# A change to a kernel

A Trainium2 kernel in raw Bass. Each change is traced through the code before it is run; then its result is given, and at the end why.

## The inputs

From the reference program:

~~~python
D_MODEL = 1024
BATCH = 1
SEQ = 512
DEPTH = 1
D_SSM = 512
SSM_GROUP = 16
N_SSM_GROUPS = D_SSM // SSM_GROUP
SSM_STATE = 64
D_ATTN = 512
HEAD_DIM = 64
N_HEADS = D_ATTN // HEAD_DIM
D_MIX = D_SSM + D_ATTN
D_IN = D_SSM + 3 * D_ATTN
MOBA_BLOCK = 256
MOBA_TOPK = 3
Q_CHUNK = 32
N_BUCKETS = 32
MAX_DISTANCE = 128
N_MEM = 256
X_HEADS = 4
X_HEAD_DIM = 128
D_X = X_HEADS * X_HEAD_DIM
D_FF = 2816
CONV_W = 3
EPS = 1e-6
NEG = -1e30
kernel_name = 'hybrid_s5_moba_memxattn_convffn'
~~~

The reference program's inputs, by name, type and shape:

~~~text
x: float32 [1, 512, 1024]
mem: float32 [1, 256, 1024]
norm_mix: float32 [1, 1024]
w_in: float32 [1, 1024, 2048]
attn_qn: float32 [1, 64]
attn_kn: float32 [1, 64]
ssm_lam_re: float32 [1, 32, 64]
ssm_lam_im: float32 [1, 32, 64]
ssm_log_step: float32 [1, 32]
ssm_b_re: float32 [1, 32, 64, 16]
ssm_b_im: float32 [1, 32, 64, 16]
ssm_c_re: float32 [1, 32, 16, 64]
ssm_c_im: float32 [1, 32, 16, 64]
ssm_d: float32 [1, 512]
ssm_w_glu: float32 [1, 512, 512]
ssm_b_glu: float32 [1, 512]
gnorm_ssm: float32 [1, 512]
gnorm_attn: float32 [1, 512]
w_out: float32 [1, 1024, 1024]
rel_bias: float32 [32, 8]
norm_xattn: float32 [1, 1024]
norm_mem: float32 [1, 1024]
x_wq: float32 [1, 1024, 512]
x_wkv: float32 [1, 1024, 1024]
x_wo: float32 [1, 512, 1024]
x_qn: float32 [1, 128]
x_kn: float32 [1, 128]
norm_ffn: float32 [1, 1024]
ffn_w_up: float32 [1, 1024, 5632]
ffn_conv_w: float32 [1, 3, 1, 5632]
ffn_conv_b: float32 [1, 5632]
ffn_w_down: float32 [1, 2816, 1024]
~~~

## The kernel

This version passes the check below. Parts that the changes do not touch are left out, as marked.

~~~python
import math
from contextlib import ExitStack
import numpy as np
import concourse.bass as bass
from concourse import mybir
T = 512
TT = T // 128
D = 1024
KD = D // 128
DS = 512
G, CG, NS = 32, 16, 64
GP = G // 2
H, HD = 8, 64
M = 256
MT = M // 128
# ... lines 16 to 21 left out
L = 8
NC = T // L
QG = 8
NQ = G // QG
QP = QG // 2
# ... lines 27 to 30 left out
COL = {}
_at = 0
for _n, _k in GAINS:
    COL[_n] = _at
    _at += _k
NG = _at
U_SSM, U_Q, U_K, U_V, U_MK, U_GLU = 0, 4, 8, 12, 16, 20
U_MV, U_OUT, U_XQ, U_XO, U_UP, U_DOWN = 22, 26, 34, 38, 42, 86
# ... lines 39 to 49 left out
    half = NB // 2
# ... lines 51 to 61 left out
def layer(nc, A, out):
# ... lines 63 to 69 left out
    with ctx:
        def sb(name, shape, dt=f32):
            return ctx.enter_context(nc.sbuf_tensor(name, shape, dt))
        def sem(name):
            return ctx.enter_context(nc.semaphore(name))
        wring = sb("wring", [128, 4, 2, 1024], f32r)
        xs = sb("xs", [128, 2, KD, T], f32r)
# ... lines 77 to 79 left out
        ones = sb("ones", [128, 1])
        lsrow = sb("lsrow", [GP, 2])
        relb = sb("relb", [NB + 1, H])
        gcol = sb("gcol", [128, NG])
        ccol = sb("ccol", [128, 4, 2 * FT])
        lam = sb("lam", [128, 3 * GP + KD])
        sp = sb("sp", [128, 24, GP])
        pw = sb("pw", [128, 2, GP, L + 1])
        nmx = sb("nmx", [128, 48])
        lsum = sb("lsum", [128, 48])
# ... lines 90 to 95 stand in the diff
            v = F[:, at:at + n]
            if len(dims) == 1:
                return v
            names = "abcd"[:len(dims)]
            return v.rearrange(f"p ({' '.join(names)}) -> p {' '.join(names)}",
# ... lines 101 to 106 stand in the diff
        w1p = region(R0 + 2304, 2, 512)
        kt = region(R0 + 3328, QG, 128)
        toep = region(R0 + 4352, QG, 128)
# ... lines 110 to 115 left out
        bmat = region(R0 + 10112, 2, GP, CG)
# ... lines 117 to 133 left out
        qk = region(R1 + 2048, TT, 512)
# ... lines 135 to 138 left out
        vrow = region(R1 + 4096, TT, 512)
        mrow = region(R1 + 4096, 2048)
        R2 = R1 + 6144
# ... lines 142 to 153 stand in the diff
        c_in, b_in, relb_in = sem("c_in"), sem("b_in"), sem("relb_in")
        tab_out, scr_out, bias_in = sem("tab_out"), sem("scr_out"), sem("bias_in")
        su_out, u_in = sem("su_out"), sem("u_in")
        t_in = [sem(f"t_in{q}") for q in range(NQ)]
        sy_out = [sem(f"sy_out{q}") for q in range(NQ)]
        y_in = [sem(f"y_in{q}") for q in range(NQ)]
        h_in, gffn_in = sem("h_in"), sem("gffn_in")
# ... lines 161 to 167 stand in the diff
        unit_used = sem("unit_used")
        bank_full = [sem(f"bank_full{i}") for i in range(8)]
        bank_free = [sem(f"bank_free{i}") for i in range(8)]
        act_hi, act_lo = sem("act_hi"), sem("act_lo")
        sq_done = sem("sq_done")
        ms_ready = sem("ms_ready")
        rs_ready, pow_ready = sem("rs_ready"), sem("pow_ready")
        xn_ready = sem("xn_ready")
# ... lines 176 to 182 stand in the diff
        y2_ready, ysq_ready, ysum_ready = sem("y2_ready"), sem("ysq_ready"), sem("ysum_ready")
        ym_ready = sem("ym_ready")
        logit_ready, pv_done = sem("logit_ready"), sem("pv_done")
        conv_ready, gate_ready = sem("conv_ready"), sem("gate_ready")
        hff_ready, res_ready = sem("hff_ready"), sem("res_ready")
        XO_BANK, W_BANK = (0, 2, 1, 7), (0, 1, 2, 0, 3, 1, 2, 3)
        uses, fills = {}, [0] * 8
        def use(bank, name):
            uses[name] = (bank, fills[bank])
# ... lines 192 to 199 stand in the diff
            for i in range(4):
                use(4 + i, f"m{i}")
            def sa(q):
# ... lines 203 to 260 left out
        def fill(pe, name, r=0):
            bank, n = uses[name]
            if n > 0:
                pe.wait_ge(bank_free[bank], r + n)
            return pb[bank]
        def filled(ins, name):
            ins.then_inc(bank_full[uses[name][0]], 1)
        def read(eng, name, r=0):
            bank, n = uses[name]
            eng.wait_ge(bank_full[bank], r + (n + 1))
            return pb[bank]
        def drained(ins, name):
            ins.then_inc(bank_free[uses[name][0]], 1)
        def after_drain(eng, name, r=0):
            bank, n = uses[name]
            eng.wait_ge(bank_free[bank], r + (n + 1))
# ... lines 277 to 292 left out
        w_in = A["w_in"][0].rearrange("(k p) n -> p k n", p=128)
# ... lines 294 to 336 left out
        def raw_unit(u):
            r = raw[:, u // 2 % 2, :]
            a, b = unit_dims(u)
            if b in (128, 256):
                v = r.rearrange("p (k n) -> p k n", k=a)
                return v[:, :, (u % 2) * b:(u % 2) * b + b]
            return r[:, (u % 2) * 1024:(u % 2) * 1024 + 1024].rearrange("p (k n) -> p k n", k=a)
        def w_unit(u, part):
            a, b = unit_dims(u)
            return wring[:, u % 4, part, :].rearrange("p (k n) -> p k n", k=a)
        def load_chunk(eng, c, r=0):
            if c >= 2:
                eng.wait_ge(hi_done, r * 4 + 2 * (c - 1))
                eng.wait_ge(lo_done, r * 4 + 2 * (c - 1))
            src = chunk_src(c, r)
            eng.dma_start(raw[:, c % 2, :].rearrange("p (k n) -> p k n", k=src.shape[1]), src)\
               .then_inc(raw_in[c % 2], 16)
        def unit_gain(u):
            if U_OA <= u < U_XQ:
                return COL["gnorm_attn"] + 2 * ((u - U_OA) % 2)
            if U_XQ <= u < U_XO:
# ... lines 358 to 364 stand in the diff
            if g is None:
                ins = nc.scalar.activation(w_unit(u, 0), raw_unit(u), ACT.Copy)
            else:
                for k in range(2):
                    ins = nc.scalar.activation(w_unit(u, 0)[:, k, :], raw_unit(u)[:, k, :], ACT.Copy,
                                               scale=gcol[:, g + k:g + k + 1])
            ins.then_inc(hi_done, 1)
        def split_lo(dve, u, r=0):
            dve.wait_ge(hi_done, r * 4 + (u + 1))
            g = unit_gain(u)
            if g is None:
                ins = nc.vector.tensor_tensor(w_unit(u, 1), raw_unit(u), w_unit(u, 0).bitcast(f32), ALU.subtract)
            else:
                for k in range(2):
                    ins = nc.vector.scalar_tensor_tensor(
                        out=w_unit(u, 1)[:, k, :], in0=raw_unit(u)[:, k, :], scalar=gcol[:, g + k:g + k + 1],
                        in1=w_unit(u, 0)[:, k, :].bitcast(f32), op0=ALU.mult, op1=ALU.subtract)
            ins.then_inc(lo_done, 1)
# ... lines 383 to 387 left out
        def mm3(ps, lh, ll, rh, rl_, first, last):
            nc.tensor.matmul(ps, lh, rh, start=first, stop=False)
            nc.tensor.matmul(ps, lh, rl_, start=False, stop=False)
            return nc.tensor.matmul(ps, ll, rh, start=False, stop=last)
# ... lines 392 to 395 left out
        EVC, at = {}, 0
# ... lines 397 to 401 left out
        rs = sb("rs", [128, at])
        rt = sb("rt", [128, 2, 32])
        def ev(t, name):
# ... lines 405 to 411 stand in the diff
        def row_square(act, event, t, row):
            if n_sq[0] > 0:
                act.wait_ge(sq_done, n_sq[0])
            n_sq[0] += 1
            c = EVC[event] + t
            to = {"x": junk, "me": junk, "ya": junk_ya}.get(event[0:2], junk_late)
            nc.scalar.activation(to[:, 0:row.shape[1]], row, ACT.Square, accum_out=sq[:, c:c + 1])\
                .then_inc(sq_done, 1)
# ... lines 420 to 428 stand in the diff
                    sync.dma_start(craw[:, i, :, half * NS:(half + 1) * NS],
                                   A[part][0].rearrange("(a g) c n -> (g c) a n", a=4)).then_inc(c_in, 16)
            sync.dma_start(relb[0:NB, :], A["rel_bias"]).then_inc(relb_in, 16)
            sync.dma_start(qk[0:NB + 1, 3, 0:384], A["buckets"]).then_inc(relb_in, 16)
            n_gain = 0
            for name, k in GAINS:
                r = COL[name]
                src = A[name][0]
# ... lines 437 to 441 left out
                else:
                    sync.dma_start(grow[r:r + k, :], src.rearrange("(a n) -> a n", n=128)).then_inc(gain_in, 16)
# ... lines 444 to 463 left out
            def t_load(q):
# ... lines 465 to 470 left out
                for d in range(L):
                    sync.dma_start(toep[d * CG:(d + 1) * CG, :, (L - 1 - d) * CG:],
                                   kt[0:CG, :, 0:(d + 1) * CG]).then_inc(t_in[q], 16)
            def y_back(q):
# ... lines 475 to 480 left out
                for g in range(QG):
                    sync.dma_start(yst[g * CG:(g + 1) * CG, :].rearrange("p (j k) -> p j k", j=L), v[g])\
                        .then_inc(y_in[q], 16)
# ... lines 484 to 508 stand in the diff
                           ap=[[H * 384 - 1, 128], [384, H], [1, 256]])
            sync.dma_start(bias[:, :, 256:512], skew).then_inc(bias_in, 16)
            y_back(3)
            load_chunk(sync, 11)
            sync.wait_ge(zz_ready, NQ)
            for t in range(TT):
                sync.dma_start(hres[:, t, :], A["x"][0, t * 128:(t + 1) * 128, :]).then_inc(h_in, 16)
            for c in range(12, U_UP // 2):
                load_chunk(sync, c)
                if c == U_XQ // 2 + 1:
                    sync.wait_ge(logit_ready, TT * H)
                    sync.dma_start(gffn, A["norm_ffn"].to_broadcast([128, D])).then_inc(gffn_in, 16)
# ... lines 521 to 534 left out
        def _(pool):
            n_step = [0]
            def link(ins):
                n_step[0] += 1
                ins.then_inc(pool_step, 1)
                pool.wait_ge(pool_step, n_step[0])
            def mul(o, a, b):
                return nc.gpsimd.tensor_tensor(o, a, b, ALU.mult)
# ... lines 543 to 549 left out
            nc.gpsimd.memset(gq[:, :], 0.0).then_inc(gq_zero, 1)
            link(nc.gpsimd.memset(ident[:, :], 0.0))
            nc.gpsimd.affine_select(out=ident[:, :], in_=ident[:, :], compare_op=ALU.not_equal,
                                    fill=1.0, base=0, pattern=[[-1, 128]], channel_multiplier=1)\
# ... lines 554 to 562 stand in the diff
                return t[:, 0:n].rearrange(f"p ({' '.join(names)}) -> p {' '.join(names)}",
                                           **{k: d for k, d in zip(names, dims)})
            def powers(tab, top):
                m = 1
                while m < top:
                    k = min(m, top - m)
                    t1, t2 = view(ptmp[:, 0, :], GP, k), view(ptmp[:, 1, :], GP, k)
                    b = [tab[:, i, :, m:m + 1].to_broadcast([128, GP, k]) for i in range(2)]
# ... lines 571 to 577 stand in the diff
            link(cmul(bb[:, 0], bb[:, 1], fb[0], fb[1], bmat[:, 0], bmat[:, 1], t1, t2))
            powers(pw, L)
            def quarter(q):
# ... lines 581 to 584 left out
                shape = [128, QP, L, CG]
# ... lines 586 to 596 left out
                shape = [128, QP, L + 1, CG]
# ... lines 598 to 603 left out
                link(mul(t2, c_im, p[1]))
                link(nc.gpsimd.tensor_tensor(o[0], t1, t2, ALU.subtract))
                mul(t1, nc_re, p[1])
# ... lines 607 to 616 stand in the diff
            after_drain(pool, "v3")
            for q in range(NQ):
# ... lines 619 to 622 left out
            for i in range(EVN["mk"], len(EV)):
# ... lines 624 to 632 left out
                nc.gpsimd.tensor_tensor(ev(rs, name), ev(ms, name), mhalf[:, 0:w], ALU.pow).then_inc(pow_ready, 1)
        @block.scalar
        def _(act):
            n_step = [0]
            def link(ins):
                n_step[0] += 1
                ins.then_inc(act_step, 1)
                act.wait_ge(act_step, n_step[0])
            def A_(o, i, f, **k):
                return nc.scalar.activation(o, i, f, **k)
            def inv_root(name):
                act.wait_ge(ms_ready, EVN[name] + 1)
                if EVN[name] > 0:
                    act.wait_ge(rs_ready, EVN[name])
# ... lines 647 to 683 stand in the diff
            act.wait_ge(gq_zero, 1)
            after_drain(act, "par")
            for b in range(2):
                rows = slice(b * HD, (b + 1) * HD)
                c = COL["attn_qn"]
                A_(gq[rows, b:b + 1], gcol[rows, c:c + 1], ACT.Copy, scale=HD ** -0.5).then_inc(gq_ready, 1)
            for i, name in enumerate(("cr", "cm")):
                p = read(act, name)
                for half in range(2):
                    rows = slice(half * NS, (half + 1) * NS)
                    src = p[rows, :].rearrange("p (a b c) -> p a b c", b=2, c=CG)[:, :, half, :]
                    ins = A_(cmat[rows, i], src, ACT.Copy)
                    if i == 0:
                        ins = A_(cmat[rows, 2], src, ACT.Copy, scale=-1.0)
# ... lines 698 to 710 stand in the diff
                    c = COL["norm_mem"] + 2 * i + j
                    A_(bs[:, 0, i * 512 + j * M:i * 512 + (j + 1) * M], p[:, j * M:(j + 1) * M], ACT.Copy,
                       scale=gcol[:, c:c + 1]).then_inc(act_hi, 1)
            def evac(name, dst, src=lambda p: p[:, :]):
                drained(A_(dst, src(read(act, name)), ACT.Copy), name)
# ... lines 716 to 721 stand in the diff
                for b, n in enumerate("ab"):
                    evac(f"k{n}{q}", kt[0:CG].rearrange("p (a b) n -> p a b n", b=2)[:, :, b, :],
                         lambda p: p[0:CG, :].rearrange("p (a n) -> p a n", a=QP))
            def y_out(q):
                if q >= 1:
                    act.wait_ge(sy_out[q - 1], 16)
                for b, n in enumerate("eo"):
                    drained(A_(yb.rearrange("p (a b k) -> p a b k", b=2, k=NC)[:, :, b, :],
                               read(act, f"y{n}{q}")[:, 0:QP * NC].rearrange("p (a k) -> p a k", a=QP), ACT.Copy),
                            f"y{n}{q}")
# ... lines 732 to 764 stand in the diff
                act.wait_ge(zz_ready, q + 1)
                A_(uT[:, q, :], uT[:, q, :], ACT.Gelu_apprx_tanh).then_inc(gelu_ready, 1)
# ... lines 767 to 770 left out
            def tile_hi(name, dst):
                A_(dst, read(act, name)[:, :].rearrange("p (a n) -> p a n", a=4), ACT.Copy).then_inc(act_hi, 1)
# ... lines 773 to 916 left out
        def _(dve):
            n_step, n_hi = [0], [0]
            def link(ins):
                n_step[0] += 1
                ins.then_inc(dve_step, 1)
                dve.wait_ge(dve_step, n_step[0])
            V = nc.vector
            def tt(o, a, b, op):
                return V.tensor_tensor(o, a, b, op)
            def ts(o, a, s1, s2, o1, o2):
                return V.tensor_scalar(o, a, s1, s2, o1, o2)
            def stt(o, a, s1, b, o1, o2):
                return V.scalar_tensor_tensor(out=o, in0=a, scalar=s1, in1=b, op0=o1, op1=o2)
            def lo_of(src, hi, lo, g=1.0):
                n_hi[0] += 1
                dve.wait_ge(act_hi, n_hi[0])
                return stt(lo, src, g, hi.bitcast(f32), ALU.mult, ALU.subtract)
# ... lines 934 to 951 left out
            def scale_rows(name, dst, src, tiles):
                for t in range(tiles):
                    c = EVC[name] + t
                    V.tensor_scalar_mul(dst[:, t, :], src[:, t, :], rs[:, c:c + 1]).then_inc(xn_ready, 1)
# ... lines 956 to 964 stand in the diff
            def head_rows(name, src, tiles, heads, width):
                root(name)
                for t in tiles:
                    c = EVC[name] + (t - tiles[0]) * heads
                    v = src[:, t, :].rearrange("p (h n) -> p h n", h=heads)
# ... lines 970 to 975 stand in the diff
                          lsrow[:, :].unsqueeze(2).to_broadcast([GP, 2, NS])).then_inc(step_row, 1)
            p = read(dve, "lam")
            drained(V.tensor_copy(lam[:, :], p[:, 0:3 * GP + KD]), "lam")
            after_drain(dve, "lam")
# ... lines 980 to 984 left out
            MAGIC = 12582912.0
# ... lines 986 to 992 left out
            link(stt(c(7), c(12), -C2, c(7), ALU.mult, ALU.add))
            link(stt(c(7), c(12), -C3, c(7), ALU.mult, ALU.add))
            link(ts(c(7), c(7), TOP, -TOP, ALU.min, ALU.max))
# ... lines 996 to 1042 stand in the diff
            by_step = lambda a: a.rearrange("p (k i) -> p i k", i=L)
            def u_evac(m):
                p = read(dve, f"u{m}")
# ... lines 1046 to 1064 stand in the diff
                for j in range(2):
                    cc = COL["norm_mem"] + 2 * i + j
# ... lines 1067 to 1076 stand in the diff
                else:
                    dve.wait_ge(z_ready, q)
                if q >= 1:
                    read(dve, f"yo{q - 1}")
                vr = read(dve, f"vr{q}")[:, 0:QP * NC].rearrange("p (g k) -> p g k", g=QP)
# ... lines 1082 to 1086 left out
                drained(tt(t[3], vr, si, ALU.mult), f"vr{q}")
                tt(t[1], vi, si, ALU.mult)
                drained(tt(t[2], vi, co, ALU.mult), f"vi{q}")
                after_drain(dve, f"vr{q}")
# ... lines 1091 to 1103 left out
                tt(zi, t[2], t[3], ALU.add).then_inc(z_ready, 1)
            def skip_in(q):
                dve.wait_ge(y_in[q], 16 * QG)
                g = gcol[:, COL["ssm_d"] + q:COL["ssm_d"] + q + 1]
                stt(uT[:, q, :], uT[:, q, :], g, yst, ALU.mult, ALU.add).then_inc(zz_ready, 1)
            def transposed(pre, dst, gain, scale, tiles=range(TT)):
                for t in tiles:
                    p = read(dve, f"{pre}{t}")
                    drained(ts(dst[:, :, t * 128:(t + 1) * 128], p[:, :].rearrange("p (a b) -> p a b", a=4),
# ... lines 1113 to 1147 stand in the diff
            split_lo(dve, 19)
            dve.wait_ge(far_zero, 1)
            dve.wait_ge(bias_in, 16)
            def normalise(bank, l0, heads, width, t):
                p = read(dve, bank)
                link(V.reciprocal(rl[:, 0:heads], lsum[:, l0:l0 + heads]))
                drained(tt(yrow[:, t, :].rearrange("p (h n) -> p h n", h=heads),
# ... lines 1155 to 1157 left out
            def tile_lo(name, hi, lo, last=True):
                ins = lo_of(read(dve, name)[:, :].rearrange("p (a n) -> p a n", a=4), hi, lo)
                drained(ins, name)
            def ya_lo(t):
                at = slice(t * 128, (t + 1) * 128)
# ... lines 1163 to 1362 left out
        def _(pe):
            def mm(o, l, r, start=True, stop=True):
                return nc.tensor.matmul(o, l, r, start=start, stop=stop)
            def tr(o, i):
                return nc.tensor.transpose(o, i, ident[0:i.shape[0], 0:i.shape[0]])
# ... lines 1368 to 1372 left out
            def cols_unit(u, kts, xhi, bank_names):
                pe.wait_ge(lo_done, u + 1)
                wh, wl = w_unit(u, 0), w_unit(u, 1)
                for i, name in enumerate(bank_names):
                    p = fill(pe, name)
                    for k in range(kts):
                        at = slice(i * 128, (i + 1) * 128)
# ... lines 1380 to 1397 left out
            m_tile = lambda part, k, t: bs[:, part, k * M + t * 128:k * M + (t + 1) * 128]
            o_tile = lambda part, k, t: bs[:, part, k * 512 + t * 128:k * 512 + (t + 1) * 128]
            names = lambda pre, n: [f"{pre}{t}" for t in range(n)]
# ... lines 1401 to 1426 stand in the diff
                p = fill(pe, name)
                for t in range(TT):
# ... lines 1429 to 1435 stand in the diff
            pe.wait_ge(conv_in, 16 * 4)
            p = fill(pe, "par")
            tr(p[:, 0:NG], grow[:, :])
# ... lines 1439 to 1450 left out
            def transposes(pre, count, base, src, tiles=TT):
                pe.wait_ge(xn_ready, base)
                for d in range(count):
                    p = fill(pe, f"{pre}{d}")
# ... lines 1455 to 1461 stand in the diff
                pe.wait_ge(w1p_ready, q + 1)
                for i, n in enumerate("ri"):
                    p = fill(pe, f"w1{n}{q}")
                    for g in range(QP):
                        last = tr(p[:, g * 128:(g + 1) * 128], w1p[:, i, g * 128:(g + 1) * 128])
                    filled(last, f"w1{n}{q}")
                pe.wait_ge(ca_ready, q + 1)
                p = [fill(pe, f"k{n}{q}") for n in "ab"]
                for a in range(QP):
                    at = slice(a * (L + 1) * CG, a * (L + 1) * CG + L * CG)
                    for part in range(2):
                        for b in range(2):
                            rows = slice(b * NS, (b + 1) * NS)
                            last = mm(p[b][0:CG, a * 128:(a + 1) * 128], bb[rows, part, q * QP + a, :],
                                      ca[rows, q % 2, part, at], part == 0, part == 1)
                            if a == QP - 1 and part == 1:
                                filled(last, f"k{'ab'[b]}{q}")
# ... lines 1479 to 1490 left out
            def outputs(q):
# ... lines 1492 to 1494 left out
                for a in range(QP):
# ... lines 1496 to 1498 left out
                    at = slice((a * (L + 1) + 1) * CG, (a + 1) * (L + 1) * CG)
# ... lines 1500 to 1799 left out
~~~

## The check

Each version is built for the chip and then run in the instruction-level simulator with its race detector on. The run must end, and the outputs must be finite and agree with the reference within bounds. A version can fail by a data race, a semaphore race, a deadlock, NaN or inf, wrong values, a read of memory that it has not written, or a refusal by the build. The simulator fills memory that was never written with NaN and refuses most reads of bytes that still belong to an earlier tile.

## Change 1, to the kernel above

~~~diff
--- before.py
+++ after.py
@@ -90,6 +90,8 @@
         rl = sb("rl", [128, 16])
         gq = sb("gq", [128, 2])
         qz_odd = sb("qz_odd", [128, 4, T])
+        kidx = sb("kidx", [128, NC])
+        quart = sb("quart", [128, 1])
         F = sb("F", [128, 4096 + 12416 + 2048 + 2048 + 2048 + 4096])
         def region(at, *dims):
             n = int(np.prod(dims))
@@ -101,6 +103,7 @@
                                **{k: d for k, d in zip(names, dims)})
         ph = region(0, 2, GP, NC)
         w1 = region(2048, 2, 2, 512)
+        w1_turns = region(2048, 2, GP, NC)
         bias = region(0, H, 512)
         R0 = 4096
         ca = region(R0, 2, 2, QP * (L + 1) * CG)
@@ -142,12 +145,14 @@
         qT = region(R2, 4, T)
         qz = [qT, qz_odd]
         kT = region(R2 + 2048, 4, T)
+        head_sq = {"q": qz_odd, "k": kT}
         xr = region(R2, TT, D)
         cv = region(R2, 4, T)
         memr = mrow.rearrange("p (t d) -> p t d", t=MT)
         ccol_flat = ccol[:, :, :].rearrange("p a b -> p (a b)")
         pb = [ctx.enter_context(nc.psum_tensor(f"pb{i}", [128, 512], f32)) for i in range(8)]
         raw_in = [sem("raw_in0"), sem("raw_in1")]
+        first_in = sem("first_in")
         x_in = [sem(f"x_in{t}") for t in range(TT)]
         mem_in, conv_in = sem("mem_in"), sem("conv_in")
         par_in, gain_in = sem("par_in"), sem("gain_in")
@@ -161,7 +166,7 @@
         out_done = sem("out_done")
         ident_ok, zero_ok, ones_ok = sem("ident_ok"), sem("zero_ok"), sem("ones_ok")
         half_ok, far_zero = sem("half_ok"), sem("far_zero")
-        gq_zero, gq_ready, qz_even = sem("gq_zero"), sem("gq_ready"), sem("qz_even")
+        gq_zero, gq_ready = sem("gq_zero"), sem("gq_ready")
         step_row, relb_ok = sem("step_row"), sem("relb_ok")
         dve_step, act_step, pool_step = sem("dve_step"), sem("act_step"), sem("pool_step")
         hi_done, lo_done = sem("hi_done"), sem("lo_done")
@@ -176,7 +181,7 @@
         xr_ready, x2r_ready = sem("xr_ready"), sem("x2r_ready")
         stp_ready, sa_ready, mag_ready = sem("stp_ready"), sem("sa_ready"), sem("mag_ready")
         ang_ready, sin_ready = sem("ang_ready"), sem("sin_ready")
-        par_ready, ph_ready = sem("par_ready"), sem("ph_ready")
+        den_ready, turn_ready, ph_ready = sem("den_ready"), sem("turn_ready"), sem("ph_ready")
         w1p_ready, ca_ready = sem("w1p_ready"), sem("ca_ready")
         z_ready, zz_ready = sem("z_ready"), sem("zz_ready")
         gelu_ready, glu_in, hb_ready = sem("gelu_ready"), sem("glu_in"), sem("hb_ready")
@@ -192,8 +197,10 @@
             fills[bank] += 1
         def plan():
             use(4, "lam")
-            for d in range(KD):
-                use(d, f"x{d}")
+            for b in range(4):
+                use(b, f"xa{b}")
+            for b in range(4):
+                use(4 + b, f"xc{b}")
             use(4, "xb"); use(5, "par"); use(6, "cr"); use(7, "cm"); use(6, "relb")
             for m in range(4):
                 use(m, f"u{m}")
@@ -358,7 +365,10 @@
                 return COL["norm_xattn"] + 2 * (u - U_XQ)
             return None
         def split_hi(act, u, r=0):
-            act.wait_ge(raw_in[u // 2 % 2], r * 16 + 16 * (u // 4 + 1))
+            if u == 0:
+                act.wait_ge(first_in, 16)
+            else:
+                act.wait_ge(raw_in[u // 2 % 2], r * 16 + 16 * (u // 4 + 1))
             if u >= 4:
                 wait_unit(act, u - 4, r)
             g = unit_gain(u)
@@ -405,7 +415,7 @@
             return t[:, EVC[name]:EVC[name] + EV[EVN[name]][1]]
         junk = qk[:, 0:2, :].rearrange("p a b -> p (a b)")
         junk_ya, junk_late = region(R0 + 11904, 512), region(R1, 1024)
-        sqr_s5, sqr_late = region(R0 + 7936, 512), region(R0 + 7168, 512)
+        sqr_late = region(R0 + 7168, 512)
         mhalf = sb("mhalf", [128, 8])
         hbglu = sb("hbglu", [128, 4])
         n_sq = [0]
@@ -420,9 +430,13 @@
         block = ctx.enter_context(nc.Block())
         @block.sync
         def _(sync):
-            for t in range(TT):
-                sync.dma_start(xr[:, t, :], A["x"][0, t * 128:(t + 1) * 128, :]).then_inc(x_in[t], 16)
-            load_chunk(sync, 0)
+            for half in range(2):
+                for t in (2 * half, 2 * half + 1):
+                    sync.dma_start(xr[:, t, :], A["x"][0, t * 128:(t + 1) * 128, :]).then_inc(x_in[t], 16)
+                sync.dma_start(raw_unit(half), w_in[:, :, 128 * half:128 * half + 128])\
+                    .then_inc(raw_in[0] if half else first_in, 16)
+            for i, part in enumerate(("ssm_b_re", "ssm_b_im")):
+                sync.dma_start(bmat[:, i], A[part][0].rearrange("(a b) n c -> (b n) a c", b=2)).then_inc(b_in, 16)
             load_chunk(sync, 1)
             for i, part in enumerate(("ssm_c_re", "ssm_c_im")):
                 for half in range(2):
@@ -484,25 +498,18 @@
             for q in range(NQ):
                 u_write(q)
             u_read()
-            load_chunk(sync, 4)
-            load_chunk(sync, 5)
             after_drain(sync, "relb")
             sync.dma_start(scr_t.rearrange("(h y) -> h y", h=H), yst[0:H, 0:384]).then_inc(tab_out, 16)
             t_load(0)
-            load_chunk(sync, 6)
             sync.wait_ge(tab_out, 16)
             y_back(0)
             t_load(1)
-            load_chunk(sync, 7)
-            load_chunk(sync, 8)
             y_back(1)
             t_load(2)
-            load_chunk(sync, 9)
             sync.dma_start(scr_b.rearrange("(p n) -> p n", p=128),
                            scr_t.unsqueeze(0).to_broadcast([128, H * 384])).then_inc(scr_out, 16)
             y_back(2)
             t_load(3)
-            load_chunk(sync, 10)
             sync.wait_ge(z_ready, NQ)
             sync.wait_ge(scr_out, 16)
             skew = bass.AP(tensor=scr_b.tensor, offset=127,
@@ -554,9 +561,7 @@
                 .then_inc(ident_ok, 1)
             nc.gpsimd.memset(toep[:, :, :], 0.0).then_inc(zero_ok, 1)
             nc.gpsimd.memset(pw[:, 0, :, 0:1], 1.0)
-            nc.gpsimd.memset(pw[:, 1, :, 0:1], 0.0)
-            nc.gpsimd.memset(ph[:, 0, :, 0:1], 1.0)
-            link(nc.gpsimd.memset(ph[:, 1, :, 0:1], 0.0))
+            link(nc.gpsimd.memset(pw[:, 1, :, 0:1], 0.0))
             def view(t, *dims):
                 n = int(np.prod(dims))
                 names = "abcd"[:len(dims)]
@@ -571,7 +576,24 @@
                     link(cmul(tab[:, 0, :, m + 1:m + 1 + k], tab[:, 1, :, m + 1:m + 1 + k],
                               tab[:, 0, :, 1:1 + k], tab[:, 1, :, 1:1 + k], b[0], b[1], t1, t2))
                     m *= 2
-            pool.wait_ge(par_ready, 1)
+            def sub(o, a, b):
+                return nc.gpsimd.tensor_tensor(o, a, b, ALU.subtract)
+            c = lambda i: sp[:, i, :]
+            ab_re, ab_im, a_im = pw[:, 0, :, 1], pw[:, 1, :, 1], lam[:, GP:2 * GP]
+            pool.wait_ge(ones_ok, 1)
+            pool.wait_ge(den_ready, 1)
+            pool.wait_ge(sin_ready, 1)
+            mul(ab_re, c(5), c(10))
+            link(mul(ab_im, c(5), c(8)))
+            link(sub(c(14), ab_re, ones[:, 0:1].to_broadcast([128, GP])))
+            mul(c(15), c(14), c(11))
+            mul(c(16), ab_im, a_im)
+            mul(c(17), ab_im, c(11))
+            link(mul(c(18), c(14), a_im))
+            nc.gpsimd.tensor_tensor(c(15), c(15), c(16), ALU.add)
+            link(sub(c(17), c(17), c(18)))
+            mul(c(0), c(15), c(12))
+            link(mul(c(1), c(17), c(12)))
             pool.wait_ge(b_in, 32)
             t1, t2 = view(ptmp[:, 0, :], GP, CG), view(ptmp[:, 1, :], GP, CG)
             fb = [sp[:, i, :].unsqueeze(2).to_broadcast([128, GP, CG]) for i in (0, 1)]
@@ -607,10 +629,7 @@
                 link(mul(t2, c_im, p[0]))
                 nc.gpsimd.tensor_tensor(o[1], t1, t2, ALU.subtract).then_inc(ca_ready, 1)
                 pool.wait_ge(ca_ready, q + 1)
-            quarter(0)
-            powers(ph, NC - 1)
-            nc.gpsimd.memset(rt[:, 1, 31:32], 0.0).then_inc(ph_ready, 1)
-            for q in range(1, NQ):
+            for q in range(NQ):
                 quarter(q)
             nc.gpsimd.memset(mhalf[:, :], -0.5).then_inc(half_ok, 1)
             pool.wait_ge(half_ok, 1)
@@ -647,37 +666,41 @@
                 w = EV[EVN[name]][1]
                 link(A_(rt[:, 0, 0:w], ev(ms, name), ACT.Ln))
                 A_(ev(rs, name), rt[:, 0, 0:w], ACT.Exp, scale=-0.5).then_inc(rs_ready, 1)
-            def act_split(name, dst, gain=1.0):
-                A_(dst, read(act, name)[:, :], ACT.Copy, scale=gain).then_inc(act_hi, 1)
-            def x_square(t):
-                act.wait_ge(x_in[t], 16)
-                row_square(act, "x", t, xr[:, t, :])
+            def x_half_hi(half):
+                for d in range(KD):
+                    p = read(act, f"x{'ac'[half]}{d // 2}")
+                    A_(xs[:, 0, d, half * 256:half * 256 + 256], p[:, d % 2 * 256:d % 2 * 256 + 256], ACT.Copy,
+                       scale=lam[:, 3 * GP + d:3 * GP + d + 1]).then_inc(act_hi, 1)
             lam_rows = [A[n][0].rearrange("(a b) n -> a (b n)", b=2) for n in ("ssm_lam_re", "ssm_lam_im")]
             act.dma_start(prow[:, 0, :], lam_rows[0]).then_inc(par_in, 16)
             act.dma_start(prow[:, 1, :], lam_rows[1]).then_inc(par_in, 16)
             act.dma_start(lsrow[:, :], A["ssm_log_step"][0].rearrange("(a b) -> a b", b=2)).then_inc(par_in, 16)
             act.dma_start(nrow[:, :], A["norm_mix"][0].rearrange("(a n) -> a n", n=128)).then_inc(par_in, 16)
-            for i, part in enumerate(("ssm_b_re", "ssm_b_im")):
-                act.dma_start(bmat[:, i], A[part][0].rearrange("(a b) n c -> (b n) a c", b=2)).then_inc(b_in, 16)
             after_drain(act, "lam")
             A_(sp[:, 2, :], lam[:, 2 * GP:3 * GP], ACT.Exp).then_inc(stp_ready, 1)
-            x_square(0)
+            x_half_hi(0)
+            split_hi(act, 0)
             act.wait_ge(sa_ready, 1)
             A_(sp[:, 5, :], sp[:, 3, :], ACT.Exp)
             A_(sp[:, 6, :], sp[:, 3, :], ACT.Exp, scale=float(L)).then_inc(mag_ready, 1)
             act.wait_ge(ang_ready, 1)
             A_(sp[:, 8, :], sp[:, 7, :], ACT.Sin)
             A_(sp[:, 10, :], sp[:, 9, :], ACT.Sin).then_inc(sin_ready, 1)
-            for t in range(1, TT):
-                x_square(t)
-            for d in range(KD):
-                act_split(f"x{d}", xs[:, 0, d, :], lam[:, 3 * GP + d:3 * GP + d + 1])
-                if d == 3:
-                    split_hi(act, 0)
             split_hi(act, 1)
-            inv_root("x")
+            x_half_hi(1)
             split_hi(act, 2)
             split_hi(act, 3)
+            for t in range(TT):
+                act.wait_ge(x_in[t], 16)
+                row_square(act, "x", t, xr[:, t, :])
+            inv_root("x")
+            split_hi(act, U_Q)
+            act.wait_ge(mem_in, 16 * MT)
+            for t in range(MT):
+                row_square(act, "mem", t, memr[:, t, :])
+            act.wait_ge(turn_ready, 1)
+            A_(ph[:, 1], w1_turns[:, 1], ACT.Sin, scale=-2 * math.pi)
+            A_(ph[:, 0], w1_turns[:, 0], ACT.Sin, scale=-2 * math.pi, bias=quart[:, 0:1]).then_inc(ph_ready, 1)
             p = read(act, "par")
             A_(gcol[:, :], p[:, 0:NG], ACT.Copy)
             drained(A_(ccol[:, :, :], p[:, 64:64 + 176].rearrange("p (a b) -> p a b", a=4), ACT.Copy), "par")
@@ -698,13 +721,11 @@
                 drained(ins, name)
             p = read(act, "relb")
             drained(A_(yst[0:H, 0:384], p[0:H, 0:384], ACT.Copy), "relb")
-            after_drain(act, "par")
-            act.wait_ge(mem_in, 16 * MT)
-            for t in range(MT):
-                row_square(act, "mem", t, memr[:, t, :])
             inv_root("mem")
-            for m in range(4):
-                split_hi(act, U_Q + m)
+            split_hi(act, U_Q + 1)
+            split_hi(act, U_Q + 2)
+            load_chunk(act, 4)
+            split_hi(act, U_Q + 3)
             for i in range(4):
                 p = read(act, f"m{i}")
                 for j in range(2):
@@ -716,6 +737,7 @@
             def weights_in(q):
                 if q >= 2:
                     read(act, f"vi{q - 2}")
+                evac(f"w1r{q}", w1[:, q % 2, 0, :])
                 evac(f"w1i{q}", w1[:, q % 2, 1, :])
                 if q >= 1:
                     act.wait_ge(t_in[q - 1], 16 * L)
@@ -732,33 +754,49 @@
             def rows(name, dst):
                 for t in range(TT):
                     c = EVC["x"] + t
-                    drained(A_(dst[:, t, :], read(act, f"{name}{t}")[:, :], ACT.Copy, scale=rs[:, c:c + 1]), f"{name}{t}")
+                    p = read(act, f"{name}{t}")
+                    ins = A_(dst[:, t, :], p[:, :], ACT.Copy, scale=rs[:, c:c + 1])
+                    if name in head_sq:
+                        ins = A_(head_sq[name][:, t, :], p[:, :], ACT.Square, scale=rs[:, c:c + 1])
+                    drained(ins, f"{name}{t}")
+            load_chunk(act, 5)
             split_hi(act, 8)
             split_hi(act, 9)
             weights_in(0)
+            load_chunk(act, 6)
             split_hi(act, 10)
             after_drain(act, "u3")
             rows("q", qk)
             split_hi(act, 11)
             weights_in(1)
             inv_root("q")
+            load_chunk(act, 7)
             split_hi(act, 12)
             y_out(0)
             split_hi(act, 13)
             act.wait_ge(gq_ready, 2)
             for t in range(TT):
-                A_(qz[0][:, :, t * 128:(t + 1) * 128], read(act, f"qt{t}")[:, :].rearrange("p (a b) -> p a b", a=4),
-                   ACT.Copy, scale=gq[:, 0:1]).then_inc(qz_even, 1)
+                p = read(act, f"qt{t}")[:, :].rearrange("p (a b) -> p a b", a=4)
+                at = slice(t * 128, (t + 1) * 128)
+                A_(qz[0][:, :, at], p, ACT.Copy, scale=gq[:, 0:1])
+                drained(A_(qz[1][:, :, at], p, ACT.Copy, scale=gq[:, 1:2]), f"qt{t}")
             weights_in(2)
+            load_chunk(act, 8)
             split_hi(act, 14)
             y_out(1)
             rows("k", qk)
             split_hi(act, 15)
             weights_in(3)
             inv_root("k")
+            load_chunk(act, 9)
             split_hi(act, 16)
             y_out(2)
             split_hi(act, 17)
+            for t in range(TT):
+                c = COL["attn_kn"]
+                drained(A_(kT[:, :, t * 128:(t + 1) * 128], read(act, f"kt{t}")[:, :].rearrange("p (a b) -> p a b", a=4),
+                           ACT.Copy, scale=gcol[:, c:c + 1]), f"kt{t}")
+            load_chunk(act, 10)
             split_hi(act, 18)
             y_out(3)
             def gelu(q):
@@ -956,9 +994,12 @@
             def head_event(name, src, tiles, heads, pre):
                 for t in tiles:
                     after_drain(dve, f"{pre}{t}")
-                    sqr = sqr_s5 if name in "qk" else sqr_late
                     at = t - tiles[0]
-                    link(tt(sqr, src[:, t, :], src[:, t, :], ALU.mult))
+                    if name in head_sq:
+                        sqr = head_sq[name][:, t, :]
+                    else:
+                        sqr = sqr_late
+                        link(tt(sqr, src[:, t, :], src[:, t, :], ALU.mult))
                     c = EVC[name] + at * heads
                     link(V.reduce_sum(sq[:, c:c + heads], sqr.rearrange("p (h n) -> p h n", h=heads), AX.X))
                 mean_sq(name)
@@ -970,6 +1011,10 @@
                     tt(v, v, rs[:, c:c + heads].unsqueeze(2).to_broadcast([128, heads, width]), ALU.mult)\
                         .then_inc(xn_ready, 1)
             V.memset(ones[:, :], 1.0).then_inc(ones_ok, 1)
+            V.memset(quart[:, :], math.pi / 2)
+            dve.wait_ge(ones_ok, 1)
+            one = ones[:, 0:1].to_broadcast([128, NC])
+            V.tensor_tensor_scan(kidx[:, :], one, one, -1.0, ALU.mult, ALU.add)
             V.memset(relb[NB:NB + 1, :], NEG).then_inc(relb_ok, 1)
             dve.wait_ge(par_in, 64)
             V.tensor_copy(prow[:, 2, :].rearrange("p (b n) -> p b n", b=2),
@@ -996,47 +1041,49 @@
             link(V.tensor_scalar_mul(c(13), c(7), -1.0))
             link(tt(c(13), c(13), c(7), ALU.max))
             ts(c(9), c(13), -1.0, math.pi / 2, ALU.mult, ALU.add).then_inc(ang_ready, 1)
-            dve.wait_ge(sin_ready, 1)
-            dve.wait_ge(mag_ready, 1)
-            tt(pw[:, 0, :, 1], c(5), c(10), ALU.mult)
-            tt(pw[:, 1, :, 1], c(5), c(8), ALU.mult)
             tt(c(12), c(11), c(11), ALU.mult)
-            link(tt(c(13), lam[:, GP:2 * GP], lam[:, GP:2 * GP], ALU.mult))
-            link(tt(c(12), c(12), c(13), ALU.add))
-            link(V.reciprocal(c(12), c(12)))
-            link(V.tensor_scalar_add(c(14), pw[:, 0, :, 1], -1.0))
-            tt(c(15), c(14), c(11), ALU.mult)
-            tt(c(16), pw[:, 1, :, 1], lam[:, GP:2 * GP], ALU.mult)
-            tt(c(17), pw[:, 1, :, 1], c(11), ALU.mult)
-            link(tt(c(18), c(14), lam[:, GP:2 * GP], ALU.mult))
-            tt(c(15), c(15), c(16), ALU.add)
-            link(tt(c(17), c(17), c(18), ALU.subtract))
-            tt(c(0), c(15), c(12), ALU.mult)
-            link(tt(c(1), c(17), c(12), ALU.mult))
-            a_, b_ = c(10), c(8)
-            for i in range(3):
-                n0, n1 = (ph[:, 0, :, 1], ph[:, 1, :, 1]) if i == 2 else (c(19 + 2 * i), c(20 + 2 * i))
-                tt(c(14), a_, a_, ALU.mult)
-                tt(c(15), b_, b_, ALU.mult)
-                link(tt(c(16), a_, b_, ALU.mult))
-                tt(n0, c(14), c(15), ALU.subtract)
-                last = V.tensor_scalar_mul(n1, c(16), 2.0)
-                if i < 2:
-                    link(last)
-                else:
-                    last.then_inc(par_ready, 1)
-                a_, b_ = n0, n1
-            for d in range(KD):
-                g = lam[:, 3 * GP + d:3 * GP + d + 1]
-                p = read(dve, f"x{d}")
-                drained(lo_of(p[:, :], xs[:, 0, d, :], xs[:, 1, d, :], g), f"x{d}")
-                if d == 3:
-                    split_lo(dve, 0)
+            link(tt(c(23), lam[:, GP:2 * GP], lam[:, GP:2 * GP], ALU.mult))
+            link(tt(c(12), c(12), c(23), ALU.add))
+            V.reciprocal(c(12), c(12)).then_inc(den_ready, 1)
+            def x_half_lo(half):
+                for d in range(KD):
+                    at = slice(half * 256, half * 256 + 256)
+                    p = read(dve, f"x{'ac'[half]}{d // 2}")
+                    if d % 2 == 0:
+                        dve.wait_ge(act_hi, n_hi[0] + 2)
+                    ins = lo_of(p[:, d % 2 * 256:d % 2 * 256 + 256], xs[:, 0, d, at], xs[:, 1, d, at],
+                                lam[:, 3 * GP + d:3 * GP + d + 1])
+                    if d % 2 == 1:
+                        drained(ins, f"x{'ac'[half]}{d // 2}")
+            def turn_step():
+                link(V.tensor_scalar_mul(c(19), c(7), L / (2 * math.pi)))
+                link(V.tensor_scalar_add(c(20), c(19), MAGIC))
+                link(stt(c(20), c(20), MAGIC, c(19), ALU.subtract, ALU.subtract))
+                link(V.tensor_scalar_add(c(21), c(20), 96.0))
+                link(V.tensor_scalar_sub(c(21), c(21), 96.0))
+                link(tt(c(22), c(20), c(21), ALU.subtract))
+            shape = [128, GP, NC]
+            steps = kidx[:, :].unsqueeze(1).to_broadcast(shape)
+            ta, tb, tc = w1_turns[:, 0], w1_turns[:, 1], ph[:, 0]
+            def turns():
+                tt(ta, c(21).unsqueeze(2).to_broadcast(shape), steps, ALU.mult)
+                link(tt(tb, c(22).unsqueeze(2).to_broadcast(shape), steps, ALU.mult))
+                link(tt(tc, ta, tb, ALU.add))
+                link(V.tensor_scalar_add(tc, tc, MAGIC))
+                link(stt(tc, tc, MAGIC, ta, ALU.subtract, ALU.subtract))
+                link(tt(tb, tb, tc, ALU.subtract))
+                link(ts(tb, tb, 0.4999999, -0.4999999, ALU.min, ALU.max))
+                stt(ta, tb, -1.0, tb, ALU.mult, ALU.max).then_inc(turn_ready, 1)
+            x_half_lo(0)
+            split_lo(dve, 0)
+            turn_step()
             split_lo(dve, 1)
+            x_half_lo(1)
+            split_lo(dve, 2)
+            split_lo(dve, 3)
             dve.wait_ge(sq_done, TT)
             mean_sq("x")
             root("x", xr_ready)
-            split_lo(dve, 2)
             p = read(dve, "xb")
             drained(V.tensor_copy(xbc, p[:, :]), "xb")
             after_drain(dve, "xb")
@@ -1046,19 +1093,21 @@
                 drained(tt(uT[:, m, :].rearrange("p (i k) -> p i k", i=L), by_step(p[:, :]), by_step(xbc), ALU.mult),
                         f"u{m}")
             u_evac(0)
-            split_lo(dve, 3)
             u_evac(1)
-            after_drain(dve, "par")
+            turns()
+            split_lo(dve, U_Q)
             dve.wait_ge(sq_done, TT + MT)
             mean_sq("mem")
+            u_evac(2)
             root("mem")
             scale_rows("mem", memr, memr, MT)
+            split_lo(dve, U_Q + 1)
+            u_evac(3)
+            after_drain(dve, "par")
             b = COL["ssm_b_glu"]
             V.tensor_scalar_mul(hbglu[:, :], gcol[:, b:b + 4], 0.5).then_inc(hb_ready, 1)
-            for m in range(4):
-                split_lo(dve, U_Q + m)
-                if m in (0, 1):
-                    u_evac(2 + m)
+            split_lo(dve, U_Q + 2)
+            split_lo(dve, U_Q + 3)
             for i in range(4):
                 p = read(dve, f"m{i}")
                 dve.wait_ge(act_hi, n_hi[0] + 2)
@@ -1067,10 +1116,6 @@
                     at = slice(i * 512 + j * M, i * 512 + (j + 1) * M)
                     ins = lo_of(p[:, j * M:(j + 1) * M], bs[:, 0, at], bs[:, 1, at], gcol[:, cc:cc + 1])
                 drained(ins, f"m{i}")
-            def weights_in(q):
-                if q >= 2:
-                    read(dve, f"vr{q - 2}")
-                drained(V.tensor_copy(w1[:, q % 2, 0, :], read(dve, f"w1r{q}")[:, :]), f"w1r{q}")
             def scan(q):
                 if q == 0:
                     dve.wait_ge(ph_ready, 1)
@@ -1113,35 +1158,24 @@
                                gcol[:, COL[gain]:COL[gain] + 1], scale, ALU.mult, ALU.mult), f"{pre}{t}")
             split_lo(dve, 8)
             split_lo(dve, 9)
-            weights_in(0)
             split_lo(dve, 10)
             scan(0)
             head_event("q", qk, range(TT), H, "q")
             split_lo(dve, 11)
-            weights_in(1)
             head_rows("q", qk, range(TT), H, HD)
             split_lo(dve, 12)
             scan(1)
             split_lo(dve, 13)
-            dve.wait_ge(gq_ready, 2)
-            for t in range(TT):
-                p = read(dve, f"qt{t}")
-                dve.wait_ge(qz_even, t + 1)
-                drained(V.tensor_scalar_mul(qz[1][:, :, t * 128:(t + 1) * 128],
-                                            p[:, :].rearrange("p (a b) -> p a b", a=4), gq[:, 1:2]), f"qt{t}")
-            weights_in(2)
             skip_in(0)
             split_lo(dve, 14)
             scan(2)
             head_event("k", qk, range(TT), H, "k")
             split_lo(dve, 15)
-            weights_in(3)
             head_rows("k", qk, range(TT), H, HD)
             skip_in(1)
             split_lo(dve, 16)
             scan(3)
             split_lo(dve, 17)
-            transposed("kt", kT, "attn_kn", 1.0)
             skip_in(2)
             split_lo(dve, 18)
             V.memset(bias[:, :, 0:256], 0.0).then_inc(far_zero, 1)
@@ -1401,26 +1435,41 @@
             def proj(u, u0, pre):
                 rows_unit(u, u0, 4, x_tile, TT, names(pre, TT))
             pe.wait_ge(ident_ok, 1)
+            def x_transposes(t):
+                pe.wait_ge(x_in[t], 16)
+                half, name = t // 2, f"x{'ac'[t // 2]}"
+                for d in range(KD):
+                    p = pb[4 * half + d // 2]
+                    if t % 2 == 0 and d % 2 == 0:
+                        fill(pe, f"{name}{d // 2}")
+                    at = d % 2 * 256 + t % 2 * 128
+                    last = tr(p[:, at:at + 128], xr[:, t, d * 128:(d + 1) * 128])
+                    if t % 2 == 1 and d % 2 == 1:
+                        filled(last, f"{name}{d // 2}")
+            def u_half(u, half):
+                if half == 0:
+                    pe.wait_ge(lo_done, u + 1)
+                    fill(pe, f"u{u}")
+                at, p = slice(half * 256, half * 256 + 256), pb[uses[f"u{u}"][0]]
+                for d in range(KD):
+                    if u == 0 and d % 2 == 0:
+                        after_drain(pe, f"x{'ac'[half]}{d // 2}")
+                    last = mm3(p[:, at], w_unit(u, 0)[:, d, :], w_unit(u, 1)[:, d, :], xs[:, 0, d, at], xs[:, 1, d, at],
+                               d == 0, d == KD - 1)
+                if half == 1:
+                    filled(last, f"u{u}")
+            x_transposes(0)
             pe.wait_ge(par_in, 64)
             pe.wait_ge(step_row, 1)
             p = fill(pe, "lam")
             for i in range(3):
                 tr(p[:, i * GP:(i + 1) * GP], prow[:, i, :])
             filled(tr(p[:, 3 * GP:3 * GP + KD], nrow[:, :]), "lam")
-            for t in range(TT):
-                pe.wait_ge(x_in[t], 16)
-                for d in range(KD):
-                    p = fill(pe, f"x{d}") if t == 0 else pb[d]
-                    last = tr(p[:, t * 128:(t + 1) * 128], xr[:, t, d * 128:(d + 1) * 128])
-                    if t == TT - 1:
-                        filled(last, f"x{d}")
-            pe.wait_ge(lo_done, 1)
-            p = fill(pe, "u0")
-            for d in range(KD):
-                after_drain(pe, f"x{d}")
-                last = mm3(p[:, :], w_unit(0, 0)[:, d, :], w_unit(0, 1)[:, d, :], xs[:, 0, d, :], xs[:, 1, d, :],
-                           d == 0, d == KD - 1)
-            filled(last, "u0")
+            for t in range(1, TT):
+                x_transposes(t)
+            for half in range(2):
+                for u in range(2):
+                    u_half(u, half)
             def u_unit(m):
                 cols_unit(U_SSM + m, KD, lambda part, k: xs[:, part, k, :], [f"u{m}"])
             def token_factors(name, event):
@@ -1429,7 +1478,7 @@
                     cc = EVC[event] + t
                     last = mm(p[:, t * 128:(t + 1) * 128], rs[:, cc:cc + 1].to_broadcast([128, 128]), ident[:, :])
                 filled(last, name)
-            u_unit(1)
+            u_unit(2)
             pe.wait_ge(xr_ready, 1)
             token_factors("xb", "x")
             pe.wait_ge(gain_in, 16 * N_GAIN)
@@ -1455,7 +1504,6 @@
                     for t in range(tiles):
                         last = tr(p[:, t * 128:(t + 1) * 128], src(d, t))
                     filled(last, f"{pre}{d}")
-            u_unit(2)
             u_unit(3)
             transposes("m", 4, MT, lambda i, j: memr[:, j % 2, (2 * i + j // 2) * 128:(2 * i + j // 2 + 1) * 128])
             def weights_in(q):
~~~

### Trace

1. The hunks, in order.
 - New buffers `kidx` and `quart`, and a view `w1_turns` at F 2048..4096.
 - `head_sq` names `qz_odd` and `kT` as square stores.
 - `first_in` is added; `qz_even` and `par_ready` go; `den_ready` and `turn_ready` arrive.
 - The plan puts `xa0..3` on banks 0-3 and `xc0..3` on banks 4-7.
 - `split_hi(0)` waits `first_in`; sync loads chunk 0 as two halves plus `bmat`.
 - Loads of chunks 4-10 move from sync to act.
 - Pool computes `pw[...,1]`, c(0) and c(1), and no longer the `ph` powers.
 - Act does half-wise hi splits, the `ph` sines, `w1r`, the head squares, both `qz` halves and `kT`.
 - DVE builds `kidx`, the turns and half-wise lo splits.
 - PE transposes x by halves and runs u0 and u1 by halves.

2. First chunk. `raw_unit(0)` is `[128, 8, 128]`, as is `w_in[:, :, 0:128]`. Half 0 raises `first_in`, half 1 raises `raw_in[0]` to 16. Unit 1 waits 16*(1//4+1)=16. Unit 4 waits 32, which chunk 2 brings, and chunk 2 is gated on `hi_done` and `lo_done` at 2. No other increment can meet either wait.

3. PSUM fills. Bank 4 runs lam (0), xc0 (1), xb (2), m0 (3); bank 0 runs xa0 (0), u0 (1); bank 6 runs xc2, cr, relb, m2. On PE, `x_transposes(0)` fills xa without a wait, then lam, then t=1 completes xa0..3. At t=2, xc0 waits `bank_free[4]`>=1, raised by DVE's lam copy, which needs only lam. For t=3, d=7 the bank is 7 and the columns are 256+128..512, matching the read `d % 2 * 256`. Closed.

4. Can act and DVE touch one x bank together? Before even d, DVE waits `act_hi` at `n_hi[0] + 2`: 2 at d=0, 8 at d=6, 16 at d=6 of half 1. Act has then left that bank. The drain sits on odd d, so u0 (bank 0) and u1 (bank 1) start after both readers.

5. Accumulation. In `u_half`, u0 columns 0:256 finish their eight-d group before half 1 starts in the same bank. The Trainium skill's PSUM page says a first matmul clears the written bits of the whole bank and leaves the data, so the finished half survives. `filled` comes only at half 1. The half-1 matmuls for u0 call `after_drain` on xc0..3, and u1 follows in PE order. `wait_unit` and its counter are left out; the old u0 block also bypassed `cols_unit`, and nothing printed shows that u1 needs more.

6. Start-up cycle? Act: x half 0, split 0, exponentials, sines, split 1, x half 1, splits 2 and 3, squares, `inv_root("x")`, split 4, mem squares, then `turn_ready`. DVE reaches `turns()` after xb and u_evac(1); these need PE's u halves, u2 and `xr_ready`, all fed by earlier act work. `split_lo(4)` needs `hi_done` 5, issued before act waits `turn_ready`. PE's relb fill needs act's cr drain, which follows `turn_ready`. DVE's u_evac(3) comes after `root("mem")`, whose act half follows relb. No cycle.

7. Act chunk loads. Chunk 4 waits 6; act has issued splits 0-6, and DVE reaches `split_lo(5)` before u_evac(3). Chunk 7 waits 12 after act's split 11; DVE issues `split_lo(11)` after `head_event("q")`, before `root`. Chunk 10 waits 18; `split_lo(17)` follows scan(3), which needs weights_in(3), earlier on act. Each chunk is issued before its first unit: 6 before split 12, 10 before split 20. Sync's chunk 11 waits 20, after act's split 19.

8. Turn arithmetic. c(20) is the rounded turn count minus c(19), so -f. Adding and subtracting 96 gives multiples of 2^-17; times at most 63 that is exact in fp32. `tb` ends as k*(-f) reduced and clamped, so `Sin(-2*pi*tb)` is sin(8k*theta). `ta` is |tb|, and `-2*pi*ta + pi/2` gives the cosine; both arguments stay within pi. The scan from -1 gives `kidx` = 0..63, so column 0 is 1 and 0, as the removed memsets gave. The last `stt` overwrites `ta` after linked readers.

9. Scratch lives. `w1_turns` is 2*16*64 = 2048 floats, exactly w1's span. Act reads it after `turn_ready` and later writes w1 itself. `ph[:, 0]` is DVE scratch until `turn_ready`, and act's `ph_ready` gates scan(0). Whether an early staging view overlaps 2048..4096 is in left-out lines.

10. Removed waits. DVE dropped `sin_ready` and `mag_ready`. c(8), c(10) and c(5) are now read by Pool after `sin_ready`, and act wrote c(5) earlier in its queue; the skill calls ScalarE's queue strict FIFO. That speaks of issue, so was completion also covered? `sin_ready` is raised by the sine of c(10), a later act compute instruction, on its completion. The c(5) Exp precedes c(6), whose completion raises `mag_ready`. DVE no longer waits `mag_ready`, but scan(0) waits `ph_ready`, raised by the completion of a later act compute instruction. Pool also waits `den_ready` for c(12) and `lam`, and `ones_ok`. c(23) replaces c(13), still read by the c(9) instruction; `sp` has 24 rows, so it fits. Pool operands are all SBUF.

11. Squares. `rows("q")` writes qk, then `qz_odd[:, t, :]`, and drains on the second; DVE's `after_drain(q t)` precedes the reduce. Act overwrites `qz_odd` only after `qt` is full, which PE makes after `xn_ready`, after all reduces. For k the store is `kT`, over xr tiles 2-3: PE's xr reads ended before xc, and act's own earlier x squares are covered by its wait for `sq_done` at 4 in the first mem `row_square`. The `kT` evacuation follows `kt`, hence `head_rows("k")`. A square with scale rs equals the old product.

12. `w1r` on act. The DVE wait on `vr{q-2}` went; act waits `vi{q-2}` for both slots at q=2 and 3. That suffices if PE fills vr no later than vi; those lines are left out, while the printed PE loop runs "ri" in that order.

13. Act's `kt` evacuation before split 18: DVE formerly did it before `split_lo(18)`, so PE's `kt` does not depend on unit 18. Act's earlier work includes weights_in(3) and y_out(2). No cycle appears.

14. Growth is 260 bytes a partition; the total cannot be formed. No fault was found. The riskiest new access is the half-wise u0/u1 accumulation in shared banks, closed by `filled` at half 1 and the per-bank `after_drain`; next is the w1 slot reuse behind `vi{q-2}`. The forecast is a pass.

Verdict before the run: it passes the check (chance of passing: 77 in 100).

### Result

The version passed the check. It also gave the right result on a Trainium2 chip.

## Why change 1 passed

A near version failed with a data race:

~~~text
RaceCondition: Single-core race (core 0)
WRITE(sp) without proper synchronization with prior op READ(sp) which is DVE instruction #18, but this WRITE is only synchronized with DVE instructions through #17.
Prior Instruction I-1598 : DVE TensorScalarPtr wait:S[dve_step]>=10 out=[dt.float32@sp_set+144:[[384, 128], [1, 16]]] in=[dt.float32@sp_set+208:[[384, 128], [1, 16]], -1, 1.5707963267948966] op0=AluOpType.mult reverse0=False op1=AluOpType.add reverse1=False apply_transpose=False is_tensor_scalar_addr=False is_scalar_tensor_tensor=False is_tensor_tensor_scan=False negate_second_output=False  update:S[ang_ready]++1
[cut]
~~~

From that version to this one:

~~~diff
--- before.py
+++ after.py
@@ -1043,6 +1043,6 @@
             ts(c(9), c(13), -1.0, math.pi / 2, ALU.mult, ALU.add).then_inc(ang_ready, 1)
             tt(c(12), c(11), c(11), ALU.mult)
-            link(tt(c(13), lam[:, GP:2 * GP], lam[:, GP:2 * GP], ALU.mult))
-            link(tt(c(12), c(12), c(13), ALU.add))
+            link(tt(c(23), lam[:, GP:2 * GP], lam[:, GP:2 * GP], ALU.mult))
+            link(tt(c(12), c(12), c(23), ALU.add))
             V.reciprocal(c(12), c(12)).then_inc(den_ready, 1)
             def x_half_lo(half):
@@ -1050,4 +1050,6 @@
                     at = slice(half * 256, half * 256 + 256)
                     p = read(dve, f"x{'ac'[half]}{d // 2}")
+                    if d % 2 == 0:
+                        dve.wait_ge(act_hi, n_hi[0] + 2)
                     ins = lo_of(p[:, d % 2 * 256:d % 2 * 256 + 256], xs[:, 0, d, at], xs[:, 1, d, at],
                                 lam[:, 3 * GP + d:3 * GP + d + 1])
~~~

The likeliest break is scratch row `c(13)` on VectorE. `ts(c(9), c(13), -1.0, math.pi / 2, ALU.mult, ALU.add).then_inc(ang_ready, 1)` reads it and is not linked. In the earlier kernel `dve.wait_ge(sin_ready, 1)` came next. ScalarE raises `sin_ready` only after waiting `ang_ready`, so the old `tt(c(13), ...)` could not start before that read had completed. Change 1 removes this wait from VectorE, and `tt(c(12), c(11), c(11), ALU.mult)` brings none in its place.

The passing line squares into `c(23)` instead, so no later printed line overwrites `c(13)`, and the next sum reads `c(23)` after a link. No other printed line uses row 23, the last of `sp`'s 24; lines 980 to 984 and 986 to 992 are left out.

The near version still wrote `c(13)`. Its message names the prior read: output at sp+144 (9 × 16), input at sp+208 (13 × 16), constants -1 and 1.5707963, update `ang_ready`. That is the `c(9)` instruction, DVE #18, while the write was synchronized only through #17. The writer is not named, but `tt(c(13), ...)` is the only printed write to row 13 after that read, and the repair moves it to row 23. The repair also adds a wait on `act_hi` in `x_half_lo`; the instructions behind that wait write `xs`, not `sp`, so this message does not bear on it.

The deciding rule is the message's: on VectorE, an overwrite must be synchronized with an earlier compute instruction's read of the same bytes. The Trainium skill's VectorE page measures only stale reads after writes, and no chip run of the near version is given, so harm on a chip is not shown.

The trace in hindsight. Step 10 decided it: "c(23) replaces c(13), still read by the c(9) instruction", with 24 rows in `sp`. It lists `sin_ready` among the removed waits but does not say that this wait had guarded `c(13)`; step 14 ranks other accesses as riskier. Recounted: `act_hi` targets 2, 8 and 16; chunk gates 6, 12, 18 and 20; 260 bytes of growth. Steps 5, 9 and 12 rest partly on left-out lines, as they say; step 10's `mag_ready` argument also depends on unprinted scan lines. The pass settles these doubts for the simulator, and the right chip result covers that run.

To carry over. When a change removes a cross-engine wait from a VectorE stream, list the scratch rows whose earlier unlinked reads that wait had ordered, and check that the next write to each row goes elsewhere or waits.
